# Two-layer transformer trunk with differential attention, gated linear attention and feed-forward

A Trainium2 kernel in Tile, and a series of changes to it. Each change is traced through the code, then its result is given.

The kernel runs a differential-attention layer and a gated-linear-attention layer (`gla`), each followed by a feed-forward block (`ffn`), on 1024 tokens of width 1024. Most operands of the large matmuls are split into a high and a low F32R part, and `mm3` adds three products per pair in PSUM, where tag "mm" has four buffers and "big" has two. Most SBUF tiles are single-buffered tags `s0`, `s1` and so on, which the phases reuse by hand-written tables, while the weights named in `order` stream through `staged` and `split_w` into the two-buffer "wh" and "wl" tags in the sequence that `order` lists. Work of a later stage is cut into units that `run` places between the steps of the current one, and Tile orders engines through the tiles they share. A tile waits for its slot until every reader of the slot's earlier tile has finished.

## The inputs

The reference program's inputs, by name, type and shape:

~~~text
x: float32 [1, 1024, 1024]
norm_mix: float32 [2, 1024]
norm_ffn: float32 [2, 1024]
norm_final: float32 [1024]
diff_w_qkv: float32 [1, 1024, 3072]
diff_w_o: float32 [1, 1024, 1024]
diff_lambda: float32 [1, 4, 64]
diff_subln: float32 [1, 128]
gla_w_in: float32 [1, 1024, 3072]
gla_w_a1: float32 [1, 1024, 16]
gla_w_a2: float32 [1, 16, 512]
gla_b_a: float32 [1, 512]
gla_norm: float32 [1, 256]
gla_w_o: float32 [1, 1024, 1024]
ffn_w_up: float32 [2, 1024, 5632]
ffn_conv_w: float32 [2, 3, 5632]
ffn_conv_b: float32 [2, 5632]
ffn_w_down: float32 [2, 2816, 1024]
~~~

## The kernel

This version passes the check below. Parts that the changes do not touch are left out, as marked.

~~~python
import math
from contextlib import ExitStack, contextmanager, nullcontext
import numpy as np
import concourse.bass as bass
import concourse.tile as tile
from concourse import mybir
from concourse._compat import with_exitstack
F32 = mybir.dt.float32
F32R = mybir.dt.float32r
I32 = mybir.dt.int32
AF = mybir.ActivationFunctionType
ALU = mybir.AluOpType
PSUM = bass.MemoryType.PSUM
DRAM = bass.MemoryType.DRAM
P = 128
D = 1024
T = 1024
NT = T // P
KT = D // P
EPS = 1e-6
HEADS = 8
ROPE_THETA = 10000.0
LAMBDA_INIT = 0.8 - 0.6 * math.exp(-0.3 * 0)
NEG = -1.0e30
GH = 4
DK = 128
DV = 256
CH = 128
NCH = T // CH
LEVELS = (64, 32, 16, 8, 4, 2, 1)
FF = 2816
NF = FF // P
UNITS = (0, 1, 1, 0, 1, 1, 1, 1)
UNITS_LAST = (1, 1, 1, 1, 1, 1, 1, 2)
UNITS_FIRST = (0, 0, 1, 1, 1, 1, 1, 1)
@with_exitstack
def trunk(ctx, tc, x, norm_mix, norm_ffn, norm_final, wqk, wv, w_o, lam_in, subln,
# ... lines 38 to 40 left out
    const = ctx.enter_context(tc.tile_pool(name="const", bufs=1))
    wpool = ctx.enter_context(tc.tile_pool(name="wpool", bufs=2))
    small = ctx.enter_context(tc.tile_pool(name="small", bufs=4))
    slots = ctx.enter_context(tc.tile_pool(name="slots", bufs=1))
    psb = ctx.enter_context(tc.tile_pool(name="psb", bufs=2, space=PSUM))
    psm = ctx.enter_context(tc.tile_pool(name="psm", bufs=4, space=PSUM))
    dram = ctx.enter_context(tc.tile_pool(name="dram", bufs=1, space=DRAM))
    ident = const.tile([P, P], F32, name="ident")
    ones_f = const.tile([P, P], F32, name="ones_f")
    nc.vector.memset(ones_f, 1.0)
    ones = const.tile([P, P], F32R, name="ones")
    nc.vector.tensor_copy(ones, ones_f)
    mhalf = const.tile([P, 1], F32, name="mhalf")
    nc.vector.memset(mhalf, -0.5)
    XH = const.tile([P, KT, T], F32R, name="XH")
    XL = const.tile([P, KT, T], F32R, name="XL")
    o_scr = dram.tile([2 * HEADS, P, T], F32, name="o_scr")
    h_scr = dram.tile([NT, P, D], F32, name="h_scr")
    r_scr = dram.tile([2, NT, P, D], F32, name="r_scr")
    g_scr = dram.tile([2, NF, P, T], F32, name="g_scr")
    def f32(ap):
        return ap.bitcast(F32)
    def slot(i, name, dt=F32, shape=None):
        return slots.tile(shape or [P, 1024], dt, name=name, tag=f"s{i}")
    class Ring:
        def __init__(self, ids, dt=F32):
            self.ids, self.n, self.dt = ids, 0, dt
# ... lines 68 to 71 left out
    def mm_ps(name):
        return psm.tile([P, 512], F32, name=name, tag="mm")
    def big_ps(name):
        return psb.tile([P, 1024], F32, name=name, tag="big")
    last_load = []
    def staged(src):
        st = wpool.tile([P, 1024], F32, name="st", tag="st", bufs=3)
        last_load.append(nc.sync.dma_start(st, src))
        return st
    order, loaded = [], []
    def prefetch(eng_lo=None):
        while len(loaded) < 2 and order and order[0] is not None:
            s = order.pop(0)
            loaded.append((s, split_w(s, eng_lo)))
    def load_w(src, eng_lo=None):
        prefetch(eng_lo)
        s, w = loaded.pop(0)
        assert str(s) == str(src), (s, src)
        return w
    def split_w(src, eng_lo=None):
        st = staged(src)
        hi, lo = (wpool.tile([P, 1024], F32R, name="w" + z, tag="w" + z, bufs=2) for z in "hl")
# ... lines 94 to 103 left out
    def in_order(new=False):
        with tc.issue_after(queue[-1]) if queue and not new else nullcontext():
            yield
        queue[:] = [next(i for i in reversed(nc.cur_bb.bb.instructions) if i.engine == mybir.EngineType.PE)]
    def mm3(ps, ah, al, bh, bl, first, last, **kw):
        nc.tensor.matmul(ps, lhsT=ah, rhs=bh, start=first, stop=False, **kw)
        nc.tensor.matmul(ps, lhsT=ah, rhs=bl, start=False, stop=False, **kw)
        nc.tensor.matmul(ps, lhsT=al, rhs=bh, start=False, stop=last, **kw)
    def project_T(ps, w, hf):
        wh, wl = (z.rearrange("p (k c) -> p k c", k=KT) for z in w)
        for k in range(KT):
            mm3(ps, wh[:, k, :], wl[:, k, :], XH[:, k, half(hf)], XL[:, k, half(hf)],
                k == 0, k == KT - 1)
# ... lines 117 to 122 left out
    def half(hf):
        return slice(512 * hf, 512 * hf + 512)
    def load_gain(src):
        return staged(src.broadcast_to([P, D]))
    def norm_rs(src, squares):
        ss = small.tile([P, 1], F32, name="ss")
        nc.scalar.activation(squares, src, AF.Square, accum_out=ss)
        ms = small.tile([P, 1], F32, name="ms")
        nc.vector.tensor_scalar(ms, ss, 1.0 / D, EPS, op0=ALU.mult, op1=ALU.add)
        rs = small.tile([P, 1], F32, name="rs")
# ... lines 133 to 138 left out
    def norm_halves(src, hn, gain):
        ss = small.tile([P, 2], F32, name="ss2")
# ... lines 141 to 143 left out
        ms = small.tile([P, 1], F32, name="ms")
        nc.vector.scalar_tensor_tensor(ms, ss[:, 0:1], EPS, ss[:, 1:2], op0=ALU.add, op1=ALU.add)
        rs = small.tile([P, 1], F32, name="rs")
# ... lines 147 to 151 left out
    def norm_to_X(hn, t):
        for g in range(2):
# ... lines 154 to 158 left out
            dst = (slice(None), slice(4 * g, 4 * g + 4), slice(t * P, (t + 1) * P))
            nc.scalar.copy(XH[dst], pv)
            nc.vector.tensor_tensor(XL[dst], pv, f32(XH[dst]), op=ALU.subtract)
    class Blocks:
# ... lines 163 to 175 left out
        def put(self, n, src, t):
            pt = mm_ps("pt")
            for k in range(4):
                nc.tensor.transpose(pt[:, k * P:(k + 1) * P], src[:, k * P:(k + 1) * P], ident)
            pv = pt.rearrange("p (a b) -> p a b", a=4)
            tok = slice(t * P, (t + 1) * P)
            for (k, hi), (_, lo) in zip(*self.parts(n)):
                ks = pv[:, k:k + hi.shape[1], :]
                nc.scalar.copy(hi[:, :, tok], ks)
                nc.vector.tensor_tensor(lo[:, :, tok], ks, f32(hi[:, :, tok]), op=ALU.subtract)
        def first_row(self, h0, t):
            for i, n in enumerate(("A11", "A12")):
                self.put(n, h0[:, half(i)], t)
# ... lines 189 to 197 left out
        def others(self, blocks, t):
            for n, src in blocks:
                self.put(n, src, t)
    waiting = []
    def flush(lag=0):
        while len(waiting) > lag:
            norm_to_X(*waiting.pop(0))
# ... lines 205 to 209 left out
    def rstd_rows(hl, y, tmp, n):
# ... lines 211 to 214 left out
        nc.scalar.activation(y, tmp, AF.Ln)
        nc.scalar.activation(y, y, AF.Exp, scale=-0.5)
        nc.vector.scalar_tensor_tensor(tmp, tmp, -0.5, y, op0=ALU.mult, op1=ALU.mult)
        nc.vector.tensor_tensor(tmp, tmp, y, op=ALU.mult)
        nc.vector.scalar_tensor_tensor(y, tmp, 1.5, y, op0=ALU.add, op1=ALU.mult)
    def accumulate_tiles(res, ts, pairs):
        ps = [mm_ps("pacc") for _ in range(2 * len(ts))]
        for n, ((gh, gl), (wh, wl)) in enumerate(pairs):
            for i, p in enumerate(ps):
                tok, dh = slice(ts[i // 2] * P, (ts[i // 2] + 1) * P), i % 2
                mm3(p, gh[:, tok], gl[:, tok], wh[:, half(dh)], wl[:, half(dh)],
                    n == 0, n == len(pairs) - 1)
        for i, p in enumerate(ps):
            r, dh = res[ts[i // 2]], i % 2
            nc.vector.tensor_tensor(r[:, half(dh)], p, r[:, half(dh)], op=ALU.add)
    def accumulate_tile(res, t, pairs):
        for dh in range(2):
            ps = mm_ps("pacc")
            for n, ((gh, gl), (wh, wl)) in enumerate(pairs):
                tok = slice(t * P, (t + 1) * P)
                mm3(ps, gh[:, tok], gl[:, tok], wh[:, half(dh)], wl[:, half(dh)],
                    n == 0, n == len(pairs) - 1)
            nc.vector.tensor_tensor(res[t][:, half(dh)], ps, res[t][:, half(dh)], op=ALU.add)
    RES = ((0, 1, 2, 3, 20, 21, 4, 5), (0, 1, 18, 3, 4, 5, 19, 20))
    G_SLOTS = ({0: (8, 9), 1: (10, 12), 2: (11, 22), 3: (23, 24), 4: (25, 14), 5: (10, 12), 6: (13, 26), 7: (6, 7)},
               {0: (8, 9), 1: (26, 10), 2: (2, 21), 3: (27, 12), 4: (11, 13), 5: (26, 10), 6: (24, 25), 7: (22, 23)})
    W_SLOTS = ({4: (15, 16), 5: (8, 9)}, {2: (14, 15), 3: (16, 17), 5: (8, 9)})
    HN = ((2, 4, 3), (18, 19, 3))
    TMP = (5, 20)
    HN2 = ((3, 4, 5), (3, 19, 20))
    S_SLOTS = ({"S2": (14, 15, 16, 17), "S3": (18, 19, 22, 25), "S4": (11, 24, 23, 27)},
               {"S2": (14, 15, 16, 17), "S3": (6, 7, 2, 21), "S4": (12, 13, 27, 11)})
    UP_W = ((0, 20, 10, 12, 13, 26, 6), (0, 4, 26, 10, 24, 25, 22))
    UP_T = (7, 23)
    UP_C = ((8, 9, 7), (8, 9, 23))
    UP_U = ((4, 3, 5), (19, 3, 20))
    UP_R = ((1, 21), (1, 5))
    UP_R2 = ((2,), (18,))
    RES2 = ((14, 15, 16, 17, 18, 19, 22, 11), (14, 15, 16, 17, 6, 7, 2, 12))
    DOWN = (((0, 20, 10, 12), (13, 26, 6, 25), (24, 23, 27, 2), (1, 21, 8, 9)),
            ((0, 4, 26, 10), (24, 25, 22, 21), (13, 27, 11, 18), (1, 5, 8, 9)))
    class OutProjection:
        def __init__(self, layer, w_out, base, res_src):
            self.layer = layer
            self.slots, self.w_slots = G_SLOTS[layer], W_SLOTS[layer]
            self.w_out, self.base, self.res_src = w_out, base, res_src
            self.res, self.g, self.pairs = [None] * NT, {}, {}
            self.raw, self.late = {}, []
        def put(self, k, cols, y):
            if k not in self.g:
                ih, il = self.slots[k]
                self.g[k] = slot(ih, "gh", F32R), slot(il, "gl", F32R)
            gh, gl = self.g[k]
            nc.scalar.copy(gh[:, cols], y)
            nc.vector.tensor_tensor(gl[:, cols], y, f32(gh[:, cols]), op=ALU.subtract)
        def stage(self, k):
            if k not in self.g and k not in self.raw:
                self.raw[k] = [staged(o_scr[self.base + k])] + ([staged(self.w_out[k])] if k in self.w_slots else [])
        def prepare(self, ks):
            for k in ks:
                self.stage(k)
                g = self.g.get(k)
                if g is None:
                    g = split(self.raw[k].pop(0), *self.slots[k], "g", None if k == 2 else nc.vector)
                if k in self.w_slots:
                    w = split(self.raw[k].pop(0) if k in self.raw else staged(self.w_out[k]), *self.w_slots[k], "w")
                else:
                    w = load_w(self.w_out[k])
                self.pairs[k] = g, w
        def first_units(self):
            early = range(6) if self.base == 0 else (0, 1, 4, 5, 3)
            late = (6, 7) if self.base == 0 else (2, 6, 7)
            def load(t):
                self.res[t] = slot(RES[self.layer][t], f"res{t}")
                nc.sync.dma_start(self.res[t], self.res_src(t))
            def begin():
                with tc.issue_after(last_load[-1].ins):
                    for t in early:
                        load(t)
                self.prepare((0, 1))
            def unit(t):
                if t in late:
                    load(t)
                accumulate_tile(self.res, t, [self.pairs[0], self.pairs[1]])
                if t == early[-1]:
                    self.stage(2)
                if t == late[0]:
                    self.prepare((2,))
            return [begin] + [lambda t=t: unit(t) for t in (*early, *late)]
        def rest(self, gain_src, up):
            layer, res = self.layer, self.res
            self.prepare((3, 4))
            pairs = [self.pairs[k] for k in (2, 3, 4)]
            for n, t in enumerate((2, 6, 3, 7, 0, 4, 1, 5)):
                if n != 1:
                    with in_order(n == 0):
                        (accumulate_tiles(res, (2, 6), pairs) if n == 0 else accumulate_tile(res, t, pairs))
                if n == 1:
                    while self.late:
                        with in_order():
                            self.late.pop(0)()
                if t % 4 > 1:
                    nc.sync.dma_start(r_scr[layer, t], res[t])
            self.prepare((5, 6, 7))
            gain = load_gain(gain_src)
            X, hn = Blocks(layer), Ring(HN[layer])
            pairs = [self.pairs[k] for k in (5, 6, 7)]
            def tile(t):
                with in_order():
                    accumulate_tile(res, t, pairs)
                nc.sync.dma_start(r_scr[layer, t], res[t])
                return norm_rs(res[t], big_ps("squares"))
            def scale(t, rs):
                h = hn("hn")
                nc.vector.scalar_tensor_tensor(h, res[t], rs, gain, op0=ALU.mult, op1=ALU.mult)
                if t % 4 < 2:
                    res[t + 2] = slot(RES[layer][t], f"res{t + 2}")
                    nc.sync.dma_start(res[t + 2], r_scr[layer, t + 2])
                return h
            done = None
            for t in range(4):
                if t == 3:
                    up.start()
                h0 = scale(t, tile(t))
                if done:
                    with in_order():
                        X.first_row(done[0], t - 1)
                    blocks = X.sums(*done, t - 1)
                rs = tile(t + 4)
                if done:
                    with in_order():
                        X.others(blocks, t - 1)
                done = h0, scale(t + 4, rs)
            with in_order():
                X.first_row(done[0], 3)
            blocks = X.sums(*done, 3)
            def last():
                with in_order():
                    X.others(blocks, 3)
            return X, last
    class UpWeights:
        def __init__(self, layer):
            self.layer, self.raw, self.n, self.w = layer, {}, 0, {}
# ... lines 358 to 362 left out
        def fetch(self, f):
            raw = self.raw[f] = [wpool.tile([P, 1024], F32, name="st", tag="st", bufs=3) for _ in range(3 if f else 2)]
            nc.sync.dma_start(raw[0], wup[self.layer, f])
            nc.sync.dma_start(raw[1], wup[self.layer, NF + f])
        def block(self, f, n, src):
# ... lines 368 to 370 left out
            w = (slot(places[i], f"uw{i}", F32R) if i < 7 else
                 wpool.tile([P, 1024], F32R, name=tag, tag=tag, bufs=2))
# ... lines 373 to 394 left out
    def ffn(layer, X, last_blocks, up, gain_src, after):
        cv = const.tile([P, 2 * NF, 4], F32, name="cv", tag="cv")
# ... lines 397 to 406 left out
        U = {}
# ... lines 408 to 417 left out
        def middle(f):
# ... lines 419 to 422 left out
            product(x, f, "S2", "T2", False)
            nc.scalar.copy(rv[:, two], x)
            product(z, f, "S3", "T3", True)
            product(x, f, "S1", "T1", False)
            nc.scalar.copy(r2, x)
            nc.vector.tensor_tensor(cu[:, two], z, r2, op=ALU.add)
        def third(f):
            x, _, _, cu, _ = U[f]
            product(x, f, "S4", "B22", False)
            nc.scalar.copy(cu[:, one], x)
        def end(f):
            _, rv, cg, cu, z = U.pop(f)
# ... lines 435 to 437 left out
            for u, c, n in ((b, cu, NF + f), (a, cg, f)):
                nc.scalar.activation(u, c, AF.Identity, bias=cv[:, n, 3:4], scale=cv[:, n, 2:3])
                nc.vector.scalar_tensor_tensor(u[:, 1:], c[:, :T - 1], cv[:, n, 1:2], u[:, 1:],
                                               op0=ALU.mult, op1=ALU.add)
                nc.vector.scalar_tensor_tensor(u[:, 2:], c[:, :T - 2], cv[:, n, 0:1], u[:, 2:],
                                               op0=ALU.mult, op1=ALU.add)
            nc.scalar.activation(a, a, AF.Silu)
            nc.vector.tensor_tensor(a, a, b, op=ALU.mult)
            nc.sync.dma_start(g_scr[layer, f], a)
# ... lines 447 to 463 left out
        end(NF - 1)
        if order:
            order.pop(0)
        res, pairs = [], {}
        for t in range(NT):
            res.append(slot(RES2[layer][t], f"res{t}"))
            nc.sync.dma_start(res[t], r_scr[layer, t])
# ... lines 471 to 475 left out
        def down(f):
            gh, gl, wh, wl = places(f)
            for hi, lo, src in ((wh, wl, wdn[layer, f]), (gh, gl, g_scr[layer, f])):
                st = staged(src)
                nc.scalar.copy(hi, st)
                nc.gpsimd.tensor_tensor(lo, st, f32(hi), op=ALU.subtract)
            pairs[f] = (gh, gl), (wh, wl)
        groups = [(0, 1), (2, 3, 4)] + [(f, f + 1) for f in range(5, NF - 3, 2)]
        assert groups[-1][-1] == NF - 4
        for f in range(3):
            down(f)
        for fs in groups:
            for f in fs:
                if f not in pairs:
                    down(f)
            for t in range(NT):
                accumulate_tile(res, t, [pairs[f] for f in fs])
        for f in range(NF - 3, NF):
            if f not in pairs:
                down(f)
        gain = load_gain(gain_src)
        prefetch()
        hn_ring = Ring(HN2[layer])
        for t in range(NT):
            accumulate_tile(res, t, [pairs[f] for f in range(NF - 3, NF)])
            flush(1)
            last = layer == 1 and t == NT - 1
            after(t, (norm_halves if last else norm_scale)(res[t], hn_ring("hn"), gain), res)
    temps = Ring([8, 10])
    def rope_stack_units(h, st, parts=False):
        roped, vt = [temps("qr"), temps("kr")], temps("vt")
        sh = slot(12, "sh")
        QL = slot(9 + 2 * (h % 2), "ql", F32R)
        QH = [slot(4 * (h % 2) + m, f"qh{m}", F32R) for m in range(2)]
        KS = [slot(4 * (h % 2) + 2 + m, f"ks{m}", F32R) for m in range(2)]
        vh, vl = (slot(18 + i, "v" + "hl"[i], F32R) for i in range(2))
        st[h] = QH, QL, KS, vh, vl
        W = {}
# ... lines 514 to 523 left out
        def dma(dst, src):
            nc.sync.dma_start(f32(dst), f32(src))
        def stack_q():
            nc.scalar.copy(QH[0], roped[0])
            nc.gpsimd.tensor_tensor(QL, roped[0], f32(QH[0]), op=ALU.subtract)
            dma(QH[1][up], QH[0][up])
            dma(QH[1][lo], QH[0][up])
            dma(QH[0][up], QH[0][lo])
        def stack_k():
            kl = slot(12, "kl", F32R)
            nc.scalar.copy(KS[0], roped[1])
            nc.gpsimd.tensor_tensor(kl, roped[1], f32(KS[0]), op=ALU.subtract)
            dma(KS[1][up], KS[0][up])
            dma(KS[1][lo], kl[up])
            dma(KS[0][up], kl[lo])
        def value(hf):
            ps = mm_ps("psv")
            project_T(ps, W[2], hf)
            nc.scalar.copy(vt[:, half(hf)], ps)
        def value_T():
            for g in range(2):
                ps = mm_ps("psw")
                for j in range(4):
                    nc.tensor.transpose(ps[:, j * P:(j + 1) * P], vt[:, (4 * g + j) * P:(4 * g + j + 1) * P], ident)
                nc.scalar.copy(vh[:, half(g)], ps)
                nc.vector.tensor_tensor(vl[:, half(g)], ps, f32(vh[:, half(g)]), op=ALU.subtract)
        def load(s):
            W[s] = load_w((wqk[2 * h], wqk[2 * h + 1], wv[h])[s], nc.vector if h == 0 else None)
# ... lines 552 to 556 left out
    def attention_consts(st):
        nc.scalar.preload_act_table_set("natural_log_exp_and_others")
        for name, i, src in (("cos", 20, cos_t), ("sin", 21, sin_t), ("mask", 22, causal)):
            st[name] = slot(i, name)
            nc.sync.dma_start(st[name], src)
        sub = const.tile([P, 1], F32, name="sub")
# ... lines 563 to 567 left out
        ls = const.tile([P, 2], F32, name="ls")
        lam = const.tile([P, 1], F32, name="lam")
        for i in range(2):
            nc.vector.tensor_tensor(lp, lv[:, 2 * i, :], lv[:, 2 * i + 1, :], op=ALU.mult)
            nc.vector.tensor_reduce(ls[:, i:i + 1], lp, axis=mybir.AxisListType.X, op=ALU.add)
        nc.scalar.activation(ls, ls, AF.Exp)
        nc.vector.tensor_tensor(lam, ls[:, 0:1], ls[:, 1:2], op=ALU.subtract)
        nc.vector.tensor_scalar(lam, lam, LAMBDA_INIT, None, op0=ALU.add)
        st["sub"], st["lam"] = sub, lam
    def attention(st, proj, value_T):
        def p_place(h, i):
            a = (23, 24)[(h + i // 4 * (i + 1)) % 2]
            return a if i > 3 else (a, 25, 47 - a, a)[i]
        a_ring = Ring([14, 15, 16, 17], F32R)
        def scores(h, i):
            w = (i + 1) * P
            QH, QL, KS, _, _ = st[h]
            qt = slice(i * P, (i + 1) * P)
            rc = small.tile([P, 2], F32, name="rc")
            sums = small.tile([P, 2], F32, name="sums")
# ... lines 588 to 603 left out
            for m in range(2):
                s_ps, pm = s[m], p[m]
                nmax = small.tile([P, 1], F32, name="nmax")
# ... lines 607 to 619 left out
        def transposes(h, i, a):
# ... lines 621 to 623 left out
            for j0 in range(0, i + 1, 4):
# ... lines 625 to 629 left out
                ah, al = (z[:, :n, b * P:(b + 1) * P] for z in aT[h, g][j0 // 4])
                nc.scalar.copy(ah, pv)
                nc.vector.tensor_tensor(al, pv, f32(ah), op=ALU.subtract)
        oT = {}
# ... lines 634 to 647 left out
        def finish(h, hf):
            o = oT[h]
            a = slot(13, "sq", F32, [P, 2, 512])
            nc.scalar.activation(a[:, 0, :], o, AF.Square)
            on = slot(27, "on")[:, :512]
            nc.scalar.mul(on, o, st["sub"])
            hl = split_rows(a[:, 0, :], 26)
            def rest():
                y = a[:, 1, :]
                rstd_rows(hl, y, a[:, 0, :], P)
                nc.vector.tensor_tensor(y, on, y, op=ALU.mult)
                if h == HEADS - 1:
                    proj.put(h, half(hf), y)
                else:
                    nc.sync.dma_start(o_scr[h, :, half(hf)], y)
            later.append(rest)
# ... lines 664 to 670 left out
        for h in range(HEADS):
            units = rope_stack_units(h + 1, st) if h + 1 < HEADS else proj.first_units()
            next_v = units.pop() if h + 1 < HEADS else None
            for i in range(NT):
                a = scores(h, i)
                for _ in range((UNITS, UNITS_FIRST, UNITS_LAST)[0 if 0 < h < HEADS - 1 else 1 if h == 0 else 2][i]):
# ... lines 677 to 680 left out
                drain()
                if i == 0 and value_T is not None:
                    value_T()
                pend.append((h, i, a))
# ... lines 685 to 688 left out
            if h + 1 == HEADS:
                drain()
                proj.late = later
            value_T = next_v
    def gla(proj):
        masks = slot(23, "masks", I32, [P, len(LEVELS), P])
        st0 = wpool.tile([P, 1024], F32, name="st", tag="st", bufs=3).bitcast(I32)
# ... lines 696 to 698 left out
        gn = const.tile([P, 2], F32, name="gn")
        nc.sync.dma_start(gn, gnorm)
        ba = const.tile([P, GH], F32, name="ba")
        nc.sync.dma_start(ba, gba)
        a2s = wpool.tile([P, 1024], F32, name="st", tag="st", bufs=3)[:, :GH * DK]
        for i in range(P // 16):
            nc.sync.dma_start(a2s[16 * i:16 * i + 16], ga2)
        a2 = slot(25, "a2", F32R)[:, :GH * DK]
        nc.vector.tensor_copy(a2, a2s)
        nc.vector.tensor_tensor(a2[64:128], a2s[64:128], f32(a2[64:128]), op=ALU.subtract)
        z1 = slot(22, "z1", F32R)
        q, k, b, vs, sr, fac = {}, {}, {}, {}, {}, {}
        d_ring = Ring([8, 9, 10, 11])
        def gates():
            st = wpool.tile([P, 1024], F32, name="st", tag="st", bufs=3)
            a1f = st[:, :KT * 16].rearrange("p (k c) -> p k c", k=KT)
            nc.sync.dma_start(a1f, ga1)
            a1 = wpool.tile([P, 1024], F32R, name="wh", tag="wh", bufs=2).rearrange("p (k c) -> p k c", k=KT)
            av = a1.rearrange("p k (n z c) -> p k n z c", n=4, z=2)
            for n in range(4):
                nc.vector.tensor_copy(av[:, :, n, 0], a1f)
                nc.vector.tensor_tensor(av[:, :, n, 1], a1f, f32(av[:, :, n, 0]), op=ALU.subtract)
            for hf in range(2):
                ps = mm_ps("psz")
                for kk in range(KT):
                    nc.tensor.matmul(ps, lhsT=a1[:, kk, :], rhs=XH[:, kk, half(hf)], start=kk == 0, stop=False)
                    nc.tensor.matmul(ps, lhsT=a1[:, kk, :], rhs=XL[:, kk, half(hf)], start=False, stop=kk == KT - 1)
                z = z1[:, half(hf)]
                nc.scalar.copy(z, ps)
                for n in (32, 96):
                    nc.vector.tensor_tensor(z[n:n + 32], ps[n:n + 32], f32(z[n:n + 32]), op=ALU.subtract)
        def qk_units(hd):
            q[hd], k[hd] = slot(2 * (hd % 2), "q"), slot(2 * (hd % 2) + 1, "k")
            W = {}
            def unit(s, hf):
                if hf == 0:
                    W[s] = load_w(gqk[2 * hd + s])
                ps = mm_ps("psq")
                project_T(ps, W[s], hf)
                if s == 0:
                    nc.scalar.mul(q[hd][:, half(hf)], ps, DK ** -0.5)
                else:
                    nc.scalar.copy(k[hd][:, half(hf)], ps)
                flush()
            return [lambda s=s, hf=hf: unit(s, hf) for s in range(2) for hf in range(2)]
        def r_units(hd):
            sr[hd] = [slot(6 + e, "r") for e in range(2)]
            W = {}
            def unit(e, hf):
                if hf == 0:
                    W[e] = load_w(gr[2 * hd + e])
                ps = mm_ps("psr")
                project_T(ps, W[e], hf)
                last = nc.scalar.activation(sr[hd][e][:, half(hf)], ps, AF.Silu)
                if e == 1 and hf == 1:
                    with tc.issue_after(getattr(last, "ins", last)):
                        nc.scalar.preload_act_table_set("natural_log_exp_and_others")
            return [lambda e=e, hf=hf: unit(e, hf) for e in range(2) for hf in range(2)]
        def v_units(hd):
            vs[hd] = [[slot(14 + 2 * i + hf, "v" + "hl"[i], F32R, [P, 4, DV]) for hf in range(2)] for i in range(2)]
            W = []
            def unit(t):
                if t == 0:
                    W.extend(load_w(gv[2 * hd + i]) for i in range(2))
                ps = mm_ps("psv")
                project_tok(ps[:, :DV], W, t)
                vh, vl = (z[t // 4][:, t % 4, :] for z in vs[hd])
                nc.scalar.copy(vh, ps[:, :DV])
                nc.vector.tensor_tensor(vl, ps[:, :DV], f32(vh), op=ALU.subtract)
            return [lambda t=t: unit(t) for t in range(NT)]
        def decay(hd):
            b[hd] = slot(4 + hd % 2, "b")
            bb, e = b[hd], slot(12, "e")
            for hf in range(2):
                ps = mm_ps("psg")
                nc.tensor.matmul(ps, lhsT=a2[:, hd * DK:(hd + 1) * DK], rhs=z1[:, half(hf)], start=True, stop=True)
                nc.scalar.activation(e[:, half(hf)], ps, AF.Abs, bias=ba[:, hd:hd + 1])
                nc.vector.tensor_scalar(bb[:, half(hf)], ps, ba[:, hd:hd + 1], 0.0, op0=ALU.add, op1=ALU.min)
            nc.scalar.activation(e, e, AF.Exp, scale=-1.0)
            nc.scalar.activation(e, e, AF.Ln, bias=1.0)
            nc.gpsimd.tensor_tensor(e, bb, e, op=ALU.subtract)
            for c in range(0, T, CH):
                nc.vector.tensor_tensor_scan(bb[:, c:c + CH], ones_f, e[:, c:c + CH], 0.0,
                                             op0=ALU.mult, op1=ALU.add)
        def chunk(z, c):
            return z[:, c * P:(c + 1) * P]
        def level_units(hd):
            acc = slot(24, "acc")
            av = acc.rearrange("p (c i) -> p c i", c=NCH)
            qq, kk, bb = q[hd], k[hd], b[hd]
            def diagonal():
                pr, ph, pl = d_ring("pr"), d_ring("ph", None, F32R), d_ring("pl", None, F32R)
                nc.gpsimd.tensor_tensor(pr, kk, qq, op=ALU.mult)
                nc.scalar.copy(ph, pr)
                nc.vector.tensor_tensor(pl, pr, f32(ph), op=ALU.subtract)
                ps = big_ps("psl")
                for hf in range(2):
                    nc.tensor.matmul(ps[:, half(hf)], lhsT=ones, rhs=ph[:, half(hf)], start=True, stop=False)
                    nc.tensor.matmul(ps[:, half(hf)], lhsT=ones, rhs=pl[:, half(hf)], start=False, stop=True)
                nc.vector.tensor_tensor(av, ps.rearrange("p (c i) -> p c i", c=NCH),
                                        ident[:, None, :].broadcast_to([P, NCH, P]), op=ALU.mult)
            def prepare(m):
                d = d_ring("d")
                def blocks(z):
                    return z.rearrange("p (n w) -> p n w", w=2 * m)
                bv, dv = blocks(bb), blocks(d)
                mid = bv[:, :, m - 1:m].broadcast_to([P, T // (2 * m), m])
                nc.vector.tensor_tensor(dv[:, :, :m], mid, bv[:, :, :m], op=ALU.subtract)
                nc.vector.tensor_tensor(dv[:, :, m:], bv[:, :, m:], mid, op=ALU.subtract)
                nc.scalar.activation(d, d, AF.Exp, scale=1.0 / 16)
                nc.gpsimd.tensor_tensor(dv[:, :, :m], dv[:, :, :m], blocks(kk)[:, :, :m], op=ALU.mult)
                nc.vector.tensor_tensor(dv[:, :, m:], dv[:, :, m:], blocks(qq)[:, :, m:], op=ALU.mult)
                return d
            def put(n, d):
                ps = big_ps("psl")
                pv, dv = (z.rearrange("p (c i) -> p c i", c=NCH) for z in (ps, d))
                ks, qs = slice(0, P - LEVELS[n]), slice(LEVELS[n], P)
                if n > 2:
                    ks = qs = slice(0, P)
                for c in range(NCH):
                    nc.tensor.matmul(pv[ks, c, qs], lhsT=dv[:, c, ks], rhs=dv[:, c, qs], start=True, stop=True)
                if n == 0:
                    nc.vector.tensor_copy(av[ks, :, qs], pv[ks, :, qs])
                else:
                    nc.vector.copy_predicated(av[ks, :, qs], masks[ks, n:n + 1, qs].broadcast_to([ks.stop, NCH, P - qs.start]),
                                              pv[ks, :, qs])
            return av, diagonal, prepare, put
        def across(hd):
            bv = b[hd].rearrange("p (c w) -> p c w", c=NCH)
            tot = bv[:, :, CH - 1:CH]
            fac[hd] = small.tile([P, NCH, 1], F32, name="fac", tag="fac", bufs=2)
            nc.scalar.activation(fac[hd], tot, AF.Exp, scale=1.0 / 16)
            kd, qd = d_ring("kd"), d_ring("qd")
            kv = kd.rearrange("p (c w) -> p c w", c=NCH)
            nc.vector.tensor_tensor(kv, tot.broadcast_to([P, NCH, CH]), bv, op=ALU.subtract)
            nc.scalar.activation(kd, kd, AF.Exp, scale=1.0 / 16)
            nc.scalar.activation(qd, b[hd], AF.Exp, scale=1.0 / 16)
            nc.gpsimd.tensor_tensor(k[hd], kd, k[hd], op=ALU.mult)
            nc.vector.tensor_tensor(q[hd], qd, q[hd], op=ALU.mult)
        def inside(hd, av):
            EH, EL = (slot(18 + i, "e" + "hl"[i], F32R, [P, 4, 2, P]) for i in range(2))
            O = slot(20, "odd", F32R, [P, 2, 4, P])
            for src, hi, lo in ((av[:, 0::2, :], EH[:, :, 0, :], EL[:, :, 0, :]),
                                (av[:, 1::2, :], O[:, 0], O[:, 1])):
                nc.scalar.copy(hi, src)
                nc.gpsimd.tensor_tensor(lo, src, f32(hi), op=ALU.subtract)
            return EH, EL, O
        def cross(hd, A):
            EH, EL, _ = A
            ps = mm_ps("psx")
            for B in range(4):
                nc.tensor.matmul(ps[:, B * P:(B + 1) * P], lhsT=chunk(k[hd], 2 * B), rhs=chunk(q[hd], 2 * B + 1),
                                 start=True, stop=True)
            pv = ps.rearrange("p (c i) -> p c i", c=4)
            nc.scalar.copy(EH[:, :, 1, :], pv)
            nc.vector.tensor_tensor(EL[:, :, 1, :], pv, f32(EH[:, :, 1, :]), op=ALU.subtract)
            for z, own, other in ((k[hd], 0, 1), (q[hd], 1, 0)):
                zv = z.rearrange("p (n c w) -> p n c w", n=4, c=2)[:, :, own, :]
                f = fac[hd].rearrange("p (n c) w -> p n c w", c=2)[:, :, other, :]
                nc.vector.tensor_tensor(zv, zv, f.broadcast_to([P, 4, P]), op=ALU.mult)
        def key_T(hd):
            kT = [d_ring("kt", None, F32R) for _ in range(2)]
            for c0, n in ((0, 4), (4, 2)):
                ps = mm_ps("psk")
                for c in range(n):
                    nc.tensor.transpose(chunk(ps, c), chunk(k[hd], c0 + c), ident)
                cols = slice(c0 * P, (c0 + n) * P)
                nc.scalar.copy(kT[0][:, cols], ps[:, :n * P])
                nc.vector.tensor_tensor(kT[1][:, cols], ps[:, :n * P], f32(kT[0][:, cols]), op=ALU.subtract)
            return kT
        def state(hd, B, kT, S):
            ps = mm_ps("pss")
            vh, vl = vs[hd]
            for i in range(2):
                c = 2 * B + i
                mm3(ps[:, :DV], chunk(kT[0], c), chunk(kT[1], c), vh[c // 4][:, c % 4, :], vl[c // 4][:, c % 4, :],
                    i == 0, i == 1)
            if B == 0:
                nc.vector.tensor_copy(S[:, 0, :], ps[:, :DV])
            else:
                f = small.tile([P, 1], F32, name="f")
                nc.vector.tensor_tensor(f, fac[hd][:, 2 * B, :], fac[hd][:, 2 * B + 1, :], op=ALU.mult)
                nc.vector.scalar_tensor_tensor(S[:, B, :], S[:, B - 1, :], f, ps[:, :DV], op0=ALU.mult, op1=ALU.add)
        def outputs(hd, hf, A, S):
            EH, EL, O = A
            vh, vl = vs[hd]
            o = big_ps("og")
            for e in range(2):
                es = slice(e * P, (e + 1) * P)
                for B in (2 * hf, 2 * hf + 1):
                    c = 512 * e + (B % 2) * 256
                    ov = o[:, c:c + 256]
                    v = [(z[B // 2][:, (2 * B) % 4, es], z[B // 2][:, (2 * B) % 4 + 1, es]) for z in (vh, vl)]
                    mm3(ov.rearrange("p (c i) -> p c i", c=2), v[0][0], v[1][0], EH[:, B], EL[:, B], True, False)
                    mm3(ov[:, P:], v[0][1], v[1][1], O[:, 0, B, :], O[:, 1, B, :], False, B == 0)
                    if B:
                        nc.tensor.matmul(ov, lhsT=S[:, B - 1, es], rhs=q[hd][:, B * 256:B * 256 + 256],
                                         start=False, stop=True)
            return o
        def finish(hd, hf, o):
            a = slot(11 if hd == GH - 1 and hf else 12, "sq", F32, [P, 2, 512])
            nc.scalar.activation(a, o.rearrange("p (e i) -> p e i", e=2), AF.Square)
            for e in range(2):
                r = sr[hd][e][:, half(hf)]
                nc.vector.scalar_tensor_tensor(r, o[:, half(e)], gn[:, e:e + 1], r, op0=ALU.mult, op1=ALU.mult)
            nc.gpsimd.tensor_tensor(a[:, 0, :], a[:, 0, :], a[:, 1, :], op=ALU.add)
            hl = split_rows(a[:, 0, :], 13)
            return lambda: normed(hd, hf, a, hl)
        def normed(hd, hf, a, hl):
            y = a[:, 1, :]
            rstd_rows(hl, y, a[:, 0, :], DV)
            for e in range(2):
                r = sr[hd][e][:, half(hf)]
                nc.vector.tensor_tensor(r, r, y, op=ALU.mult)
                if hd == GH - 1:
                    proj.put(2 * hd + e, half(hf), r)
                else:
                    nc.sync.dma_start(o_scr[HEADS + 2 * hd + e, :, half(hf)], r)
        def run(units, n=1):
            for _ in range(n):
                if units:
                    units.pop(0)()
        for u in qk_units(0):
            u()
        nc.scalar.preload_act_table_set("natural_log_exp_and_others")
        nxt = v_units(0)
        gates()
        run(nxt, 2)
        decay(0)
        for hd in range(GH):
            vu = nxt
            av, diagonal, prepare, put = level_units(hd)
            diagonal()
            ds = []
            for n, m in enumerate(LEVELS):
                ds.append(prepare(m))
                if n >= 1:
                    put(n - 1, ds[n - 1])
                run(vu)
            put(len(LEVELS) - 1, ds[-1])
            run(vu, NT)
            last = hd == GH - 1
            nxt = r_units(hd) + (proj.first_units() if last else qk_units(hd + 1))
            across(hd)
            A = inside(hd, av)
            run(nxt)
            cross(hd, A)
            run(nxt)
            kT = key_T(hd)
            S = slot(21, "S", F32, [P, 3, DV])
            for B in range(3):
                if B < 2:
                    run(nxt)
                state(hd, B, kT, S)
            if not last:
                decay(hd + 1)
            run(nxt, 2)
            rest = finish(hd, 0, outputs(hd, 0, A, S))
            run(nxt, 2)
            rest()
            rest = finish(hd, 1, outputs(hd, 1, A, S))
            run(nxt, 1)
            if not last:
                nxt = v_units(hd + 1)
                run(nxt, 2)
            else:
                run(nxt, 3)
            rest()
            if last:
                run(nxt, NT)
    for h in range(HEADS):
        order += [wqk[2 * h], wqk[2 * h + 1], wv[h]]
    for layer, w_out in enumerate((w_o, g_o)):
        order += [w_out[k] for k in ((0, 1, 2, 3, 6, 7), (0, 1, 4, 6, 7))[layer]] + [None]
        if layer == 0:
            order += [gqk[0], gqk[1]]
            for hd in range(GH):
                order += [gv[2 * hd], gv[2 * hd + 1]]
                order += [gr[2 * hd], gr[2 * hd + 1]]
                order += [gqk[2 * hd + 2], gqk[2 * hd + 3]] if hd + 1 < GH else []
    st = {}
    x_ring, h_ring = Ring([14, 15, 16, 17, 0, 1, 2, 3]), Ring([4, 5, 6, 7])
    xts = []
    for t in range(NT):
        xts.append(x_ring("xt"))
        nc.sync.dma_start(xts[t], x[t * P:(t + 1) * P, :])
        if t == 0:
            nc.sync.dma_start(ident, ident_in)
            gain = load_gain(norm_mix[0:1, :])
        if t == 3:
            prefetch(nc.vector)
    attention_consts(st)
    load, rope, stack_q, stack_k, value, value_T = rope_stack_units(0, st, True)
    for t in range(NT):
        norm_to_X(norm_scale(xts[t], h_ring("hn0"), gain), t)
        if t == 3:
# ... lines 995 to 1005 left out
    value(1)
    proj = OutProjection(0, w_o, 0, lambda t: x[t * P:(t + 1) * P, :])
    attention(st, proj, value_T)
    up = UpWeights(0)
    X, last_blocks = proj.rest(norm_ffn[0:1, :], up)
    def keep(t, hn, res):
        nc.sync.dma_start(h_scr[t], res[t])
        waiting.append((hn, t))
# ... lines 1014 to 1018 left out
    def store(t, hn, res):
        for cols in (half(0), half(1)) if t == NT - 1 else (slice(0, D),):
            nc.sync.dma_start(out[t * P:(t + 1) * P, cols], hn[:, cols])
    ffn(1, X, last_blocks, up, norm_final, store)
def _constants():
# ... lines 1024 to 1030 left out
    cos = np.tile(np.cos(ang), (2, 1)).astype(f4)
    sin = np.tile(np.sin(ang) * sign, (2, 1)).astype(f4)
# ... lines 1033 to 1039 left out
def _stationary(w):
    n = w.shape[1] // P
    return np.ascontiguousarray(w.reshape(KT, P, n, P).transpose(2, 1, 0, 3)).reshape(n, P, KT * P)
def _units(w):
    s = _stationary(w)
    s[NF:] = np.concatenate([s[NF:, :, 512:], s[NF:, :, :512]], axis=2)
    return s
def _moving(w):
    n = w.shape[1] // 256
    return np.ascontiguousarray(w.reshape(2, 4, P, n, 256).transpose(3, 0, 2, 1, 4)).reshape(2 * n, P, 1024)
# ... lines 1050 to 1054 left out
def _layout(a):
    order = _rope_order()
    wq = a["diff_w_qkv"][0]
    qk = _stationary(wq[:, :2048]).reshape(2, HEADS, P, KT, P)[..., order]
    qk = np.ascontiguousarray(qk.transpose(1, 0, 2, 3, 4)).reshape(2 * HEADS, P, 1024)
    wi = a["gla_w_in"][0]
    gqk = _stationary(wi[:, :1024]).reshape(2, GH, P, 1024)
# ... lines 1062 to 1081 left out
def kernel(**inputs):
# ... lines 1083 to 1086 left out
    for name, a in _layout({k: np.asarray(v) for k, v in inputs.items()}).items():
        a = np.ascontiguousarray(a)
        arrays[f"in_{name}_dram"] = a
        args.append(nc.dram_tensor(f"in_{name}_dram", a.shape, mybir.dt.from_np(a.dtype), kind="ExternalInput").ap())
    args.append(nc.dram_tensor("out_0_dram", (T, D), F32, kind="ExternalOutput").ap())
# ... lines 1092 to 1096 left out
~~~

## The check

Each version is built for the chip and then run in the instruction-level simulator with its race detector on. The run must end, and the outputs must be finite and agree with the reference within bounds. A version can fail by a data race (a PSUM bank conflict among them), a semaphore race, a deadlock, NaN or inf, wrong values, a read of memory that it has not written, or a refusal by the build. The simulator fills memory that was never written with NaN and refuses most reads of bytes that still belong to an earlier tile. Tile gives a tile its slot at its first write; tiles of one tag take their slots in the order in which the code first writes them, while other ready work may be reordered; a deadlock over slots is found when the kernel is built.

## Change 1, to the kernel above

~~~diff
--- before.py
+++ after.py
@@ -713,7 +713,7 @@
             st = wpool.tile([P, 1024], F32, name="st", tag="st", bufs=3)
             a1f = st[:, :KT * 16].rearrange("p (k c) -> p k c", k=KT)
             nc.sync.dma_start(a1f, ga1)
-            a1 = wpool.tile([P, 1024], F32R, name="wh", tag="wh", bufs=2).rearrange("p (k c) -> p k c", k=KT)
+            a1 = slot(10, "a1", F32R).rearrange("p (k c) -> p k c", k=KT)
             av = a1.rearrange("p k (n z c) -> p k n z c", n=4, z=2)
             for n in range(4):
                 nc.vector.tensor_copy(av[:, :, n, 0], a1f)
@@ -742,18 +742,21 @@
                 flush()
             return [lambda s=s, hf=hf: unit(s, hf) for s in range(2) for hf in range(2)]
         def r_units(hd):
-            sr[hd] = [slot(6 + e, "r") for e in range(2)]
+            sr[hd] = [slot((26 if hd % 2 == 0 else 6) + e, "r") for e in range(2)]
             W = {}
             def unit(e, hf):
                 if hf == 0:
                     W[e] = load_w(gr[2 * hd + e])
                 ps = mm_ps("psr")
                 project_T(ps, W[e], hf)
-                last = nc.scalar.activation(sr[hd][e][:, half(hf)], ps, AF.Silu)
-                if e == 1 and hf == 1:
-                    with tc.issue_after(getattr(last, "ins", last)):
-                        nc.scalar.preload_act_table_set("natural_log_exp_and_others")
+                nc.scalar.copy(sr[hd][e][:, half(hf)], ps)
             return [lambda e=e, hf=hf: unit(e, hf) for e in range(2) for hf in range(2)]
+        def silu(hd, behind):
+            with tc.issue_after(behind):
+                for e in range(2):
+                    last = nc.scalar.activation(sr[hd][e], sr[hd][e], AF.Silu)
+            with tc.issue_after(last.ins):
+                nc.scalar.preload_act_table_set("natural_log_exp_and_others")
         def v_units(hd):
             vs[hd] = [[slot(14 + 2 * i + hf, "v" + "hl"[i], F32R, [P, 4, DV]) for hf in range(2)] for i in range(2)]
             W = []
@@ -832,9 +835,10 @@
             kv = kd.rearrange("p (c w) -> p c w", c=NCH)
             nc.vector.tensor_tensor(kv, tot.broadcast_to([P, NCH, CH]), bv, op=ALU.subtract)
             nc.scalar.activation(kd, kd, AF.Exp, scale=1.0 / 16)
-            nc.scalar.activation(qd, b[hd], AF.Exp, scale=1.0 / 16)
+            last = nc.scalar.activation(qd, b[hd], AF.Exp, scale=1.0 / 16)
             nc.gpsimd.tensor_tensor(k[hd], kd, k[hd], op=ALU.mult)
             nc.vector.tensor_tensor(q[hd], qd, q[hd], op=ALU.mult)
+            return last.ins
         def inside(hd, av):
             EH, EL = (slot(18 + i, "e" + "hl"[i], F32R, [P, 4, 2, P]) for i in range(2))
             O = slot(20, "odd", F32R, [P, 2, 4, P])
@@ -918,15 +922,16 @@
             for _ in range(n):
                 if units:
                     units.pop(0)()
-        for u in qk_units(0):
-            u()
+        qk = qk_units(0)
+        run(qk)
         nc.scalar.preload_act_table_set("natural_log_exp_and_others")
-        nxt = v_units(0)
         gates()
+        run(qk)
+        decay(0)
+        run(qk, 2)
+        nxt = r_units(0) + v_units(0)
         run(nxt, 2)
-        decay(0)
         for hd in range(GH):
-            vu = nxt
             av, diagonal, prepare, put = level_units(hd)
             diagonal()
             ds = []
@@ -934,35 +939,35 @@
                 ds.append(prepare(m))
                 if n >= 1:
                     put(n - 1, ds[n - 1])
-                run(vu)
+                run(nxt)
             put(len(LEVELS) - 1, ds[-1])
-            run(vu, NT)
             last = hd == GH - 1
-            nxt = r_units(hd) + (proj.first_units() if last else qk_units(hd + 1))
-            across(hd)
+            behind = across(hd)
             A = inside(hd, av)
+            silu(hd, behind)
             run(nxt)
             cross(hd, A)
             run(nxt)
             kT = key_T(hd)
+            run(nxt)
+            qk = [] if last else qk_units(hd + 1)
             S = slot(21, "S", F32, [P, 3, DV])
             for B in range(3):
                 if B < 2:
-                    run(nxt)
+                    run(qk)
                 state(hd, B, kT, S)
-            if not last:
+            if last:
+                nxt = proj.first_units()
+                run(nxt, 2)
+            else:
                 decay(hd + 1)
-            run(nxt, 2)
+                run(qk)
+                nxt = r_units(hd + 1) + v_units(hd + 1)
             rest = finish(hd, 0, outputs(hd, 0, A, S))
-            run(nxt, 2)
+            run(qk or nxt, 1 if qk else 2)
             rest()
             rest = finish(hd, 1, outputs(hd, 1, A, S))
-            run(nxt, 1)
-            if not last:
-                nxt = v_units(hd + 1)
-                run(nxt, 2)
-            else:
-                run(nxt, 3)
+            run(nxt, 4 if last else 2)
             rest()
             if last:
                 run(nxt, NT)
@@ -973,8 +978,8 @@
         if layer == 0:
             order += [gqk[0], gqk[1]]
             for hd in range(GH):
+                order += [gr[2 * hd], gr[2 * hd + 1]]
                 order += [gv[2 * hd], gv[2 * hd + 1]]
-                order += [gr[2 * hd], gr[2 * hd + 1]]
                 order += [gqk[2 * hd + 2], gqk[2 * hd + 3]] if hd + 1 < GH else []
     st = {}
     x_ring, h_ring = Ring([14, 15, 16, 17, 0, 1, 2, 3]), Ring([4, 5, 6, 7])
~~~

The change runs r_units ahead of v_units, replaces their per-half Silu with a per-head silu(hd, behind), alternates r's slots, moves a1 to slot 10 and reorders the gates and weight loads. Two things are to be checked: whether slots 10, 26 and 27 hold no other live tile when a1 and r take them, and whether the run() counts finish each unit before silu, state and outputs need its result.

Layer 0's `ffn` fills all three slots through `DOWN[0]`, but the last readers of those tiles stand before `gla`. In `gla`, slot 10 is also named by `d_ring = Ring([8, 9, 10, 11])`, first used in `diagonal()`. `gates()` stands before that, and a1's last readers are its own 32 matmuls (2 halves, 8 `kk`, 2 each). Slots 26 and 27 have no other tile in `gla` until head 3's `begin` prepares `G_SLOTS[1][1]`, `(26, 10)`. Head 2's r is last read in the `rest()` that ends head 2, and head 3's r is in 6 and 7. Units of head hd+1 that run before head hd's last `rest()` write the other pair, so neither waits for the other.

`nxt` holds 4 r units and 8 v units. Two run before a head, seven among `LEVELS`, and one each after `silu`, `cross` and `key_T`: 12. The r units end at level `n` = 1, before `silu`; the v units end before `state` and `outputs`. The four qk units run as 2 + 1 + 1, before the next `diagonal()`. Weights are thus asked for as gr, gv, gqk, which is the new `order`. Head 3's nine `first_units` run as 2 + 2 + 4 + 1.

Verdict: it passes the check.

Result: the version passed the check.

## Change 2, on top of change 1

~~~diff
--- before.py
+++ after.py
@@ -713,7 +713,7 @@
             st = wpool.tile([P, 1024], F32, name="st", tag="st", bufs=3)
             a1f = st[:, :KT * 16].rearrange("p (k c) -> p k c", k=KT)
             nc.sync.dma_start(a1f, ga1)
-            a1 = slot(10, "a1", F32R).rearrange("p (k c) -> p k c", k=KT)
+            a1 = wpool.tile([P, 1024], F32R, name="wh", tag="wh", bufs=2).rearrange("p (k c) -> p k c", k=KT)
             av = a1.rearrange("p k (n z c) -> p k n z c", n=4, z=2)
             for n in range(4):
                 nc.vector.tensor_copy(av[:, :, n, 0], a1f)
~~~

In gates(), the a1 tile moves from slot 10 to the two-buffer "wh" tag of wpool, which split_w also uses. Two things are to be checked: whether a1 can obtain a "wh" slot where gates() stands between the units of qk_units(0), and whether the weights that prefetch loads after it still obtain theirs in the order in which load_w hands them out.

`prefetch()` near the end of `ffn` loads `gqk[0]` and `gqk[1]`, and `split_w` gives each a "wh" tile, so both buffers are taken. `run(qk)` then runs only unit (s=0, hf=0); its `load_w` finds two entries in `loaded` and loads nothing. Next, `gates()` makes a1, the third "wh" tile. `gqk[0]` still has a reader in unit (0, 1) and `gqk[1]` has readers in units (1, 0) and (1, 1), and all three stand after `gates()`.

Those units write PSUM tiles "psq" of tag "mm". In the code they follow the "psz" tiles of `gates()`, and tiles of one tag are first written in code order. The first write of "psz" is the matmul with `lhsT=a1[:, kk, :]`. So a1 waits for a weight's release, the release waits for "psq", "psq" waits behind "psz", and "psz" waits for a1.

The sequence in `order` is unchanged, so the assertion in `load_w` holds. The "wh" tile of `gr[0]`, made when `gqk[1]` is taken, stands behind a1 in its tag and offers no way round. The build finds the circle.

Verdict: it deadlocks.

Result: the version deadlocked.

~~~text
DeadlockException: Deadlock detected!
Tile wh_10695 (needed by I-10696, InstTensorCopy from kernel.py::719) is waiting for a slot of tag 'wh' (without tag= or offset=, a tile's tag is its name) of pool 'wpool' (bufs=2); all of that tag's slots are held by wh_10273, wh_10279.
Tile st_10932 (needed by I-10933, InstDMACopy from kernel.py::79) is waiting for a slot of tag 'st' (without tag= or offset=, a tile's tag is its name) of pool 'wpool' (bufs=3); all of that tag's slots are held by st_10693, st_10791, st_10855.
If the tiles on a line above must be live at the same time, raise bufs= for their tag or give some of them another tag.
  line 1097, in kernel: with tile.TileContext(nc, schedule_with_timeline_sim=True) as tc:
~~~

## Change 3, on top of change 1

~~~diff
--- before.py
+++ after.py
@@ -713,7 +713,7 @@
             st = wpool.tile([P, 1024], F32, name="st", tag="st", bufs=3)
             a1f = st[:, :KT * 16].rearrange("p (k c) -> p k c", k=KT)
             nc.sync.dma_start(a1f, ga1)
-            a1 = slot(10, "a1", F32R).rearrange("p (k c) -> p k c", k=KT)
+            a1 = wpool.tile([P, 1024], F32R, name="wh", tag="wh", bufs=2).rearrange("p (k c) -> p k c", k=KT)
             av = a1.rearrange("p k (n z c) -> p k n z c", n=4, z=2)
             for n in range(4):
                 nc.vector.tensor_copy(av[:, :, n, 0], a1f)
@@ -922,15 +922,13 @@
             for _ in range(n):
                 if units:
                     units.pop(0)()
-        qk = qk_units(0)
-        run(qk)
+        for u in qk_units(0):
+            u()
         nc.scalar.preload_act_table_set("natural_log_exp_and_others")
+        nxt = r_units(0) + v_units(0)
         gates()
-        run(qk)
+        run(nxt, 2)
         decay(0)
-        run(qk, 2)
-        nxt = r_units(0) + v_units(0)
-        run(nxt, 2)
         for hd in range(GH):
             av, diagonal, prepare, put = level_units(hd)
             diagonal()
~~~

The change puts a1 back under the "wh" tag, runs all of qk_units(0) before gates(), and runs two units of r_units(0) between gates() and decay(0). Two things are to be checked: whether a1 can obtain a "wh" slot beside the weights that prefetch already holds, and whether load_w still meets the weights in the sequence that order lists.

At the start of `gla` the two "wh" buffers hold `gqk[0]` and `gqk[1]`, from the `prefetch()` in `ffn`. The loop over `qk_units(0)` takes `gqk[0]` for units (0, 0) and (0, 1). At unit (1, 0) `load_w` prefetches `gr[0]`, the third "wh" tile, which gets the buffer of `gqk[0]` once those two units have read it. Then a1 is the fourth and needs the buffer of `gqk[1]`. Its readers, units (1, 0) and (1, 1), are written ahead of `gates()`, and their "psq" tiles precede "psz" in tag "mm". Nothing that a1 waits for stands behind it.

The first unit of `r_units(0)` calls `load_w(gr[0])`, which prefetches `gr[1]` as the fifth "wh" tile. It takes a1's buffer after the 32 matmuls of `gates()`, which stand before it.

`loaded` is popped as `gqk[0]`, `gqk[1]`, `gr[0]`; then `gr[1]` at level `n` = 0 and `gv[0]`, `gv[1]` at `n` = 2, since two of the twelve units in `nxt` have run by then. `order` lists exactly that sequence. `decay(0)` still follows `gates()`, which writes its z1.

Verdict: it passes the check.

Result: the version passed the check.

## Change 4, to the kernel above

~~~diff
--- before.py
+++ after.py
@@ -749,11 +749,14 @@
                     W[e] = load_w(gr[2 * hd + e])
                 ps = mm_ps("psr")
                 project_T(ps, W[e], hf)
-                last = nc.scalar.activation(sr[hd][e][:, half(hf)], ps, AF.Silu)
-                if e == 1 and hf == 1:
-                    with tc.issue_after(getattr(last, "ins", last)):
-                        nc.scalar.preload_act_table_set("natural_log_exp_and_others")
+                nc.scalar.copy(sr[hd][e][:, half(hf)], ps)
             return [lambda e=e, hf=hf: unit(e, hf) for e in range(2) for hf in range(2)]
+        def silu(hd, behind):
+            with tc.issue_after(behind):
+                for e in range(2):
+                    last = nc.scalar.activation(sr[hd][e], sr[hd][e], AF.Silu)
+            with tc.issue_after(last.ins):
+                nc.scalar.preload_act_table_set("natural_log_exp_and_others")
         def v_units(hd):
             vs[hd] = [[slot(14 + 2 * i + hf, "v" + "hl"[i], F32R, [P, 4, DV]) for hf in range(2)] for i in range(2)]
             W = []
~~~

In r_units, a plain copy from PSUM replaces the Silu activation and the table preload after it, and both move into a new function, silu(hd, behind). Two things are to be checked: whether sr[hd] has passed through Silu by the time finish multiplies by it, and whether the Exp and Ln activations of gla run with their table set loaded.

`unit(e, hf)` in `r_units` now ends with `nc.scalar.copy(sr[hd][e][:, half(hf)], ps)`, so the tile receives the raw projection. In `gla`, Silu now stands only in the body of `def silu(hd, behind):`. The diff adds no call of it, and no line of `gla` after that `def` calls it: the head loop goes through `across(hd)`, `inside(hd, av)`, `cross(hd, A)`, `key_T(hd)` and on to `finish` as before. A nested function that is never called emits no instruction.

`finish` therefore computes `o * gn * r` with r unactivated, where the layer asks for r times its sigmoid. A strongly negative r, whose gate should be almost zero, passes at full size. `normed` multiplies this by `y` and hands it to `proj.put` or `o_scr` for all four heads, so it enters layer 1's residual and the output.

The table set is not at fault. The preload ahead of `nxt = v_units(0)` remains, and with no Silu issued in `gla`, its Exp and Ln activations stay in "natural_log_exp_and_others", which holds both by the Trainium skill's page "ScalarE: Activation LUTs". All waits are met and the run ends, with an ungated layer in its result.

Verdict: it gives wrong values.

Result: the version gave wrong values.

~~~text
output 0 (1, 1024, 1024): relative error 7.420e-01 (under 2e-2 is asked for); farthest at (0, 46, 286): -140.4937744140625 for -5.780237197875977
~~~
